# A change to a kernel

A Trainium2 kernel in raw Bass. Each change is traced through the code before it is run; then its result is given, and at the end why.

## The inputs

From the reference program:

~~~python
D_MODEL = 1024
BATCH = 1
SEQ = 256
DEPTH = 1
MEM_LEN = 256
N_MIXERS = 4
GROUP_WIDTH = D_MODEL // N_MIXERS
N_HEADS = 4
HEAD_DIM = GROUP_WIDTH // N_HEADS
GLA_KEY_DIM = HEAD_DIM // 2
GLA_LOWRANK = 16
GLA_GATE_NORM = 16.0
GDN_CONV = 4
CHUNK = 64
ROPE_BASE = 10000.0
XATTN_HEADS = 4
XATTN_HEAD_DIM = D_MODEL // XATTN_HEADS
D_FF = 2816
FFN_CONV = 3
EPS = 1e-6
IN_SPLITS = (
    GROUP_WIDTH, GROUP_WIDTH, GROUP_WIDTH, GROUP_WIDTH,
    GROUP_WIDTH, GROUP_WIDTH, GROUP_WIDTH, N_HEADS, N_HEADS, GROUP_WIDTH,
    N_HEADS * GLA_KEY_DIM, N_HEADS * GLA_KEY_DIM, GROUP_WIDTH, GLA_LOWRANK, GROUP_WIDTH,
    GROUP_WIDTH, GROUP_WIDTH, GROUP_WIDTH, GROUP_WIDTH,
)
IN_WIDTH = sum(IN_SPLITS)
DEPTH_2 = 2
GRID_W = 64
CTX_LEN = 256
D_FF_2 = 2752
N_MOD = 9
D_FOURIER = D_MODEL // 2
FOURIER_CH = 128
FOURIER_GROUPS = D_FOURIER // FOURIER_CH
D_SGU = D_MODEL // 2
SGU_CH = 128
SGU_GROUPS = D_SGU // SGU_CH
CHUNK_2 = 128
HEAD_DIM_2 = 128
N_KV_HEADS = 2
def setup_inputs(seed=0):
    out = dict(first_inputs(seed))
    for name, value in second_inputs(seed + 1).items():
        if name != "x":
            out[name + "_2"] = value
    return out
def setup_inputs(seed=0):
    import zlib
    import numpy as np
    out = dict(_drawn_inputs(seed))
    spreads = {}
    factors = {'gdn_norm_w': 8.0,
     'gla_gk_bias': 8.0,
     'gla_norm_w': 8.0,
     'hgrn_norm_w': 8.0,
     'xattn_norm_w': 8.0,
     'mem_norm_w': 8.0,
     'ffn_norm_w': 3.953,
     'final_norm_w': 2.733,
     'ctx_2': 3.536,
     'g_ffn1_2': 5.278,
     'g_mix_2': 4.672,
     'g_ffn2_2': 5.176,
     'g_v_2': 8.0,
     'b_s_2': 8.0,
     'g_q_2': 8.0,
     'g_k_2': 8.0}
    for name, (base, spread) in spreads.items():
        noise = np.random.default_rng([zlib.crc32(name.encode()), seed]).standard_normal(out[name].shape)
        drawn = base * np.exp(spread * noise) if base else spread * noise
        out[name] = __import__('jax').numpy.asarray(drawn.astype(out[name].dtype))
    for name, factor in factors.items():
        out[name] = (out[name] * factor).astype(out[name].dtype)
    return out
~~~

## The kernel

This version passes the check below. Parts that the changes do not touch are left out, as marked.

~~~python
from contextlib import ExitStack
import numpy as np
import concourse.bass as bass
from concourse import mybir
F32 = mybir.dt.float32
F32R = mybir.dt.float32r
I32 = mybir.dt.int32
ACT = mybir.ActivationFunctionType
ALU = mybir.AluOpType
AX_X = mybir.AxisListType.X
P = 128
T = 256
D = 1024
KT = D // P
SLOTS = 3
CHUNK = 2048
EPS = 1e-6
HEADS = 4
HD = 64
FF_TILES = 22
HALF = FF_TILES // 2
# ... lines 22 to 26 left out
RQ, RK, BQ, BK, BV, CQ, DQ, CK, DF, RV, CV, DI, RG, BG, CG, DG = 0, 2, 4, 6, 8, 10, 11, 13, 14, 16, 18, 20, 22, 24, 26, 28
# ... lines 28 to 65 left out
        self.bank = 2 * self.slot
def steps(job):
    return [Step(job, c) for c in range(job.n)]
def build(nc, io, plan):
# ... lines 70 to 86 left out
    with ExitStack() as ctx:
        def sb(name, shape, dt=F32, scope=ctx):
            return scope.enter_context(nc.sbuf_tensor(name, shape, dt))
        def sem(name):
            return ctx.enter_context(nc.semaphore(name))
        psum = ctx.enter_context(nc.psum_tensor("psum", [P, 8, 512], F32))
# ... lines 93 to 96 left out
        xn_hi = sb("xn_hi", [P, KT, 2 * T], F32R)
# ... lines 98 to 110 stand in the diff
        b_mod = sb("b_mod", [P, 144])
        c_in = sb("c_in", [P, KT, 2])
        c_pad = sb("c_pad", [P, KT, C_AT + 32])
        mrow = sb("mrow", [P, 256])
        X = slice(0, T)
        C = slice(T, 2 * T)
        XC = slice(0, 2 * T)
        cols = io["cols"]
        def col(name, k=0):
            return small[:, cols[name] + k:cols[name] + k + 1]
        raw_landed = [sem(f"raw_landed{s}") for s in range(SLOTS)]
# ... lines 122 to 192 left out
        def pe_token_major(pe, job, span, after_tile=None):
            for s in steps(job):
                bank_free(pe, s)
                pe.wait_ge(lo_ready, s.g + 1)
                for tt in range((span.stop - span.start) // P):
                    tok = slice(span.start + tt * P, span.start + (tt + 1) * P)
                    for k in range(KT):
                        w = slice(k * 256, (k + 1) * 256)
                        mm = three_passes(pe, psum[:, s.bank + tt // 2, (tt % 2) * 256:(tt % 2) * 256 + 256],
                                          (xn_hi[:, k, tok], xn_lo[:, k, tok]),
                                          (w_hi[:, s.slot, w], w_lo[:, s.slot, w]), k == 0, k == KT - 1)
                    if tt + 1 == (span.stop - span.start) // P:
# ... lines 205 to 212 stand in the diff
                for k in k_order:
                    w = slice((n * k_tiles + k) * P, (n * k_tiles + k + 1) * P)
                    mm = three_passes(pe, psum[:, s.bank + n, 0:T], (w_hi[:, s.slot, w], w_lo[:, s.slot, w]),
# ... lines 216 to 219 left out
        class Norm:
            made, scaled, split, squared, added = 0, 0, 0, 0, 0
# ... lines 222 to 240 left out
            def act_squares_after(self, act):
                def evac(s):
# ... lines 243 to 246 left out
                    if self.first_tile is not None and k + self.tiles == KT:
# ... lines 248 to 250 left out
                        act.activation(nrm[:, k + 1, 0:self.w], xc[:, k + 1, self.span], ACT.Square).then_inc(n_sq, 1)
                    else:
                        act.wait_ge(evacuated, s.g + 1)
                        act.activation(nrm[:, tile, 0:self.w], xc[:, tile, self.span], ACT.Square).then_inc(n_sq, 1)
                return evac
            def pool(self, pool):
                for k in range(1, KT - self.direct):
                    pool.wait_ge(n_sq, self.squared_base + k // self.tiles + 1)
                    if k > 1 or self.added_base:
                        pool.wait_ge(n_added, self.added_base + k - 1)
# ... lines 261 to 270 stand in the diff
                if self.out is None:
                    self.act_high(act, range(KT))
# ... lines 273 to 280 stand in the diff
                    for h in range(self.halves):
                        t, o = slice(h * T, (h + 1) * T), slice(self.span.start + h * T, self.span.start + (h + 1) * T)
                        if self.shift is None:
                            act.activation(xn_hi[:, k, o], nrm[:, k, t], ACT.Copy).then_inc(n_hi, 1)
                        else:
                            act.activation(xn_hi[:, k, o], self.dst(k, t), ACT.Identity, bias=self.shift(k, h)).then_inc(n_hi, 1)
            def dve(self, dve):
# ... lines 288 to 304 stand in the diff
                    if self.out is None and k and not self.pool_low:
# ... lines 306 to 308 left out
            def dve_scale(self, dve, k):
                r = rstd[:, 0:self.w]
                for h in range(self.halves):
                    t, o = slice(h * T, (h + 1) * T), slice(self.span.start + h * T, self.span.start + (h + 1) * T)
                    dve.scalar_tensor_tensor(self.dst(k, t), xc[:, k, o], self.scale(k, h), r[:, t], ALU.mult, ALU.mult).then_inc(n_scaled, 1)
            def dve_low(self, dve, k):
                dve.wait_ge(n_hi, self.split_base + (k + 1) * self.halves)
# ... lines 316 to 336 left out
        AT = {
# ... lines 338 to 342 left out
            "gdn_dve": dict(cleared=1, conv=10, rows=13, tok=14, spread=16, cums=17, difference=18, tail=19,
                            sums=20, unit=25, log_ratio=26, tokens=28, strict=34, queries=40, u0=41,
                            s1=42, rest=44, u1=45, out=46),
# ... lines 346 to 352 stand in the diff
        tensor = nc.tensor
# ... lines 354 to 363 left out
        def need(eng, name, result):
            eng.wait_ge(stage_sem[name], AT[name][result])
        def bank(b):
            return psum[:, b, :]
        def area(at, n, w=P):
            return work[:, at:at + n * w].rearrange("p (n t) -> p n t", t=w)
# ... lines 370 to 376 stand in the diff
        tril_strict = sb("tril_strict", [P, P], scope=mix)
        second_half = sb("second_half", [P, 6, HD], scope=mix)
        decay = sb("decay", [P, HEADS, T], scope=mix)
        gk_up = sb("gk_up", [P, P], scope=mix)
        gt = sb("gt", [P, 2, P], scope=mix)
# ... lines 382 to 388 stand in the diff
                sp.dma_start(MIX[name][:], io[name]).then_inc(tables_in, 16)
        UP = 16 * T
        ret_a = work[:, UP + 10 * T:UP + 16 * T].rearrange("p (h n) -> p h n", h=HEADS)
        ret_v = area(UP + 8 * T, 2, T)
        def retention_dve_angles(dve, o):
            ang, kk_ = (work[:, UP + i * T:UP + (i + 1) * T] for i in range(2))
            dve.wait_ge(tables_in, 16 * len(MIX))
            o(dve.tensor_copy(ang, pos[:, :]))
            o(dve.tensor_scalar(ang, ang, col("freq"), None, ALU.mult))
# ... lines 398 to 464 left out
        ssum, unit_tmp = area(0, 4, T), area(1024, 4, T)
        g_spread, b_spread = NT, QT
        sq4 = area(4096, 4, T)
# ... lines 468 to 479 left out
        def one_bank(b, w=P):
            return psum[:, b, :].rearrange("p (n t) -> p n t", t=w)
        def two_banks(b, w=P):
            return psum[:, b:b + 2, :].rearrange("p b (n t) -> p (b n) t", t=w)
        def newton(dve, o, y, v, tmp, result=None):
# ... lines 485 to 557 left out
        def delta_dve_difference(dve, o):
# ... lines 559 to 561 left out
            gc8 = small[:, cols["gcol"]:cols["gcol"] + 8].unsqueeze(2).to_broadcast([P, 8, P])
            o(dve.tensor_tensor(RT, two_banks(5), gc8, ALU.subtract), "difference")
# ... lines 564 to 570 stand in the diff
            qs, ks = z[:, BQ:BQ + 2, :], z[:, BK:BK + 2, :]
            o(dve.scalar_tensor_tensor(qs, qs, HD ** -0.5, sq4[:, 0:2, :], ALU.mult, ALU.mult))
            o(dve.tensor_tensor(ks, ks, sq4[:, 2:4, :], ALU.mult), "unit")
# ... lines 574 to 643 left out
        def delta_pe_rows(pe, o):
# ... lines 645 to 652 left out
            for nh in range(8):
                mm = pe.matmul(two_banks(3)[:, nh, :], b_spread[:, nh, :], ident[:, :], start=True, stop=True)
            o(mm, "beta_rows")
# ... lines 656 to 662 stand in the diff
            need(pe, "gdn_act", "q_decay")
# ... lines 664 to 728 left out
        def delta_pe_out(pe, o, h):
# ... lines 730 to 733 left out
            pe.matmul(psum[r, 2, c + P:c + T], U1[:, f], QT[:, 4 + h, :], start=True, stop=False)
# ... lines 735 to 741 stand in the diff
        KD, FD = SOFT, decay[:, 0:3, :]
        PR = [area(6400 + i * 768, 3, T) for i in range(2)]
        SD = [area(6144 + n * 1024, 8) for n in range(2)]
# ... lines 745 to 749 left out
        lv_cum, lv_exp, lv_qk, lv_pe = sem("level_cum"), sem("level_decays"), sem("level_scaled"), sem("level_scores")
        resets_set = sem("resets_set")
# ... lines 752 to 759 left out
            o(dve.tensor_scalar(U3[:, 0, :], U3[:, 0, :], 1.0 / 16.0, None, ALU.mult), "log_f")
            o(dve.tensor_scalar(z[:, CQ, :], z[:, CQ, :], (HD // 2) ** -0.5, None, ALU.mult), "scaled")
# ... lines 762 to 844 left out
        def gated_dve_out(dve, o):
# ... lines 846 to 855 left out
            dve.wait_ge(copied_act, 1)
# ... lines 857 to 865 stand in the diff
            act.wait_ge(copied_dve, 1)
            act.activation(S6[:, 4:6, :].rearrange("p b (x c) -> p b x c", c=T)[:, :, :, P:T],
                           psum[:, 4:6, :].rearrange("p b (x c) -> p b x c", c=T)[:, :, :, P:T], ACT.Copy).then_inc(copied_act, 1)
        def gated_pool_first(pool):
            pool.wait_ge(n_lo, memory.split_base + KT)
# ... lines 871 to 920 left out
# ... lines 921 to 938 stand in the diff
        def post_pe_sums(pe, i):
            pe.wait_ge(post_sq, i + 1)
            if i < 2:
# ... lines 942 to 966 stand in the diff
            dve.wait_ge(post_hi, i + 1)
            dve.tensor_tensor(xn_lo[:, pair(i), X], z[:, pair(i), :], xn_hi[:, pair(i), X].bitcast(F32), ALU.subtract).then_inc(post_lo, 1)
        at_scores, at_max, at_exp, at_norm, at_turn, at_pt, at_out, at_hi, at_lo, at_top, at_inverse = (sem(x) for x in (
# ... lines 970 to 975 left out
        class Attention:
# ... lines 977 to 1021 left out
            def act(self, act):
# ... lines 1023 to 1033 left out
                for u in range(2 * self.heads):
# ... lines 1035 to 1037 left out
                    scale = self.scale if self.scales is None else self.scales[:, u:u + 1]
                    act.activation(PROB[u % 2][:, 0:self.keys], psum[:, SCORES[u % 3], 0:self.keys], ACT.Exp, scale=scale,
                                   bias=at_col[:, u % 2:u % 2 + 1], accum_out=at_col[:, 2 + u % 2:3 + u % 2]).then_inc(at_exp, 1)
# ... lines 1041 to 1046 left out
            def dve(self, dve):
# ... lines 1048 to 1053 left out
                def row_max(u):
                    dve.wait_ge(at_scores, self.u0 + u + 1)
                    top, bias = at_col[:, 4 + u % 2:5 + u % 2], at_col[:, u % 2:u % 2 + 1]
# ... lines 1057 to 1334 left out
        half_done, half_added = sem("half_chunk_done"), sem("half_chunk_added")
        class HalfNorm(Norm):
# ... lines 1337 to 1342 left out
                Norm.squared += 1
# ... lines 1344 to 1353 stand in the diff
                    t = slice(h * T, (h + 1) * T)
# ... lines 1355 to 1376 left out
            def act_square_half(self, act, h):
                t, tile = slice(h * T, (h + 1) * T), slice(KT - self.tiles, KT)
                act.activation(nrm[:, tile, t], xc[:, tile, t], ACT.Square).then_inc(n_sq, 1)
            def act_squares_after(self, act):
                each = super().act_squares_after(act)
                def evac(s):
                    if s.c < self.job.n - 1:
                        each(s)
                    else:
                        act.activation(col("tables", self.j), col("freq"), ACT.Abs_reciprocal_sqrt)
                        act.wait_ge(half_added, self.i + 1)
                        self.act_square_half(act, 0)
# ... lines 1389 to 1396 stand in the diff
                    act.wait_ge(n_scaled, self.scaled_base + h * KT + k + 1)
                    act.activation(xn_hi[:, k, t], nrm[:, k, t], ACT.Identity, bias=self.shift(k, h)).then_inc(n_hi, 1)
            def act_rest(self, act):
# ... lines 1400 to 1403 left out
                self.act_high_half(act, 0, range(2, 5))
# ... lines 1405 to 1428 stand in the diff
            def dve_low_half(self, dve, h, k):
                t = slice(h * T, (h + 1) * T)
                dve.wait_ge(n_hi, self.split_base + h * KT + k + 1)
                dve.scalar_tensor_tensor(xn_lo[:, k, t], nrm[:, k, t], self.shift(k, h), xn_hi[:, k, t].bitcast(F32),
                                         ALU.add, ALU.subtract).then_inc(n_lo, 1)
# ... lines 1434 to 1440 left out
            def dve_last(self, dve, gate):
# ... lines 1442 to 1463 stand in the diff
                        self.dve_scaled_half(dve, 1, k)
                        self.dve_low_half(dve, 1, k - 1)
                    self.dve_low_half(dve, 1, KT - 1)
# ... lines 1467 to 1487 left out
        class ContextNorm(Norm):
            def act_squares(self, act):
                act.wait_ge(ctx_in, 16)
                act.wait_ge(n_lo, ffn.split_base + KT)
                for k in range(0, KT, self.tiles):
                    act.activation(nrm[:, k:k + self.tiles, 0:T], xc[:, k:k + self.tiles, C], ACT.Square).then_inc(n_sq, 1)
        class FinalNorm(Norm):
# ... lines 1495 to 1497 left out
            def act_squares_after(self, act):
                def evac(s):
                    act.wait_ge(evacuated, s.g + 1)
# ... lines 1501 to 1521 stand in the diff
                    for k in k_order:
# ... lines 1523 to 1534 left out
            def dve_residual(self, dve):
# ... lines 1536 to 1541 stand in the diff
            dve.scalar_tensor_tensor(joint, scales[:, 0, :, 0], D ** 0.5, w, ALU.mult, ALU.mult).then_inc(final_scale, 1)
# ... lines 1543 to 1675 left out
            def o(ins):
                nonlocal n
                n += 1
                ins.then_inc(g_dve, 1)
                dve.wait_ge(g_dve, n)
# ... lines 1681 to 1736 left out
        qk_tmp = sb("qk_tmp", [P, 12, T], scope=l1)
        v2 = sb("v2", [P, 4, T], scope=l1)
        ax_cos, ax_sin = sb("ax_cos", [P, T], scope=l1), sb("ax_sin", [P, T], scope=l1)
        ax_in, r_sq, r_sum, r_mean, r_guess, r_dve, r_unit, r_turned, r_done = (sem(x) for x in (
            "axial_in", "keys_squares", "keys_sums", "keys_mean_squares", "keys_guess", "keys_dve", "keys_unit", "qk_turned", "qk_rotated"))
        s_sq, s_sum, s_mean, s_guess, s_dve = (sem(x) for x in (
            "query_squares", "query_sums", "query_mean_squares", "query_guess", "query_scales"))
        k_mean, k_rstd = area(0, 4, T), area(4 * T, 4, T)
        keys4, keys_tmp = qk12[:, 8:12, :], qk_tmp[:, 8:12, :]
        turn_tmp = area(8 * T, 2, T)
        q_mean, q_scale, q_tmp = (work[:, 8064 + 16 * i:8080 + 16 * i] for i in range(3))
# ... lines 1748 to 1750 left out
        memory = Norm(C, lambda k, h: col("mem_norm_w", k), tiles=2, pool_low=True)
# ... lines 1752 to 1764 left out
        k1, v1, q1 = z[:, 0:8, :], z[:, 8:16, :].rearrange("p (n a) t -> p n (a t)", n=2), z[:, 16:24, :]
# ... lines 1766 to 1772 stand in the diff
        def _(sp):
            sp.dma_start(xc[:, :, X], io["x"]).then_inc(residual_in, 16)
            for name in START:
                sp.dma_start(START[name][:], io[name]).then_inc(start_in, 16)
            for at in range(len(loads)):
                load(sp, at)
                if at == SLOTS - 1:
                    sp.dma_start(xc[:, :, C], io["mem"]).then_inc(mem_in, 16)
# ... lines 1781 to 1786 left out
        def _(pe):
            pe.wait_ge(start_in, 16 * len(START))
            pe.wait_ge(set_up, 2)
            first.pe(pe)
            ret_order, delta_order, gated_order = order(pe, "ret_pe"), order(pe, "gdn_pe"), order(pe, "gat_pe")
# ... lines 1792 to 1795 left out
            pe.wait_ge(tables_in, 16 * len(MIX))
            retention_pe_turned(pe, ret_order)
# ... lines 1798 to 1804 stand in the diff
            win_pe(pe, "w_in_small", 0)
# ... lines 1806 to 1896 left out
            def turn_keys():
                pe.wait_ge(r_unit, 1)
                pe.matmul(bank(6), rot[:, :], kx, start=True, stop=True).then_inc(r_turned, 1)
            def turn_queries(n):
# ... lines 1901 to 1903 left out
                pe.matmul(bank(7 - n % 2), rot[:, :], qk12[:, 2 * n:2 * n + 2, :], start=True, stop=True).then_inc(r_turned, 1)
            def beside_queries(c):
                if c == 0:
# ... lines 1907 to 1913 stand in the diff
                    turn_queries(0)
                if c == 3:
                    turn_queries(1)
            def beside_values(tt):
# ... lines 1918 to 1921 left out
                if tt == 2:
# ... lines 1923 to 1929 stand in the diff
            pe.wait_ge(evacuated, jobs["v2"].base + 1)
            pe.wait_ge(s_mean, 1)
# ... lines 1932 to 1939 left out
        def _(act):
# ... lines 1941 to 1994 left out
            gated_order = order(act, "gat_act")
# ... lines 1996 to 2009 left out
# ... lines 2010 to 2023 stand in the diff
# ... lines 2024 to 2070 left out
        def _(dve):
# ... lines 2072 to 2077 left out
            ret_order, delta_order, gated_order = order(dve, "ret_dve"), order(dve, "gdn_dve"), order(dve, "gat_dve")
# ... lines 2079 to 2141 left out
            run_dve_spread(dve)
# ... lines 2143 to 2164 stand in the diff
            post_dve_low(dve, 3)
# ... lines 2166 to 2192 left out
            def o(ins):
                nonlocal n
                n += 1
                ins.then_inc(r_dve, 1)
                dve.wait_ge(r_dve, n)
# ... lines 2198 to 2203 left out
                dve.wait_ge(r_done, at)
# ... lines 2205 to 2211 stand in the diff
                    o(dve.tensor_tensor(keys_tmp, keys_tmp, k_mean, ALU.mult))
                    o(dve.scalar_tensor_tensor(k_rstd, keys_tmp, 1.5, k_rstd, ALU.add, ALU.mult))
                    dve.scalar_tensor_tensor(keys4, keys4, col("g_k"), k_rstd, ALU.mult, ALU.mult).then_inc(r_unit, 1)
# ... lines 2215 to 2222 left out
            run_dve(dve, jobs["v2"], None)
# ... lines 2224 to 2230 stand in the diff
            dve.tensor_tensor(q_tmp, q_tmp, q_mean, ALU.mult).then_inc(s_dve, 1)
# ... lines 2232 to 2264 left out
def shape_tables():
    f64 = np.float64
# ... lines 2267 to 2273 stand in the diff
            rot[m + 32, m] = -1.0
        else:
# ... lines 2276 to 2282 stand in the diff
    t["triu"] = i[:, None] <= i[None, :]
    t["tril_strict"] = i[:, None] > i[None, :]
# ... lines 2285 to 2299 left out
    for m in range(P):
        where = (np.arange(T) // grid_w if m < HD else np.arange(T) % grid_w).astype(np.float32)
# ... lines 2302 to 2326 left out
def kernel(**inp):
# ... lines 2328 to 2336 left out
    tables = shape_tables()
# ... lines 2338 to 2349 left out
    at = dict(zip(names, np.cumsum([0] + widths[:-1])))
# ... lines 2351 to 2374 left out
        for half in range(2):
# ... lines 2376 to 2398 left out
    def block(name, a):
        nonlocal width
        full = np.zeros((P, a.shape[1]), np.float32)
        full[:a.shape[0]] = a
        blocks.append(full)
        cols[name] = width
        width += a.shape[1]
# ... lines 2406 to 2414 left out
    block("gdn_dt", inp["gdn_dt_bias"].T)
    block("gdn_a_log", inp["gdn_a_log"].T)
    block("rate", np.zeros((P, 1)))
# ... lines 2418 to 2423 stand in the diff
            for tile in range(2):
                head_gain[i * HD:(i + 1) * HD, 2 + 2 * j + tile] = inp[name][0]
    block("head_gain", head_gain)
# ... lines 2427 to 2433 left out
    full, dn = CHUNK, HALF * P
# ... lines 2435 to 2438 left out
        for half in range(2):
# ... lines 2440 to 2448 left out
~~~

## The check

Each version is built for the chip and then run in the instruction-level simulator with its race detector on. The run must end, and the outputs must be finite and agree with the reference within bounds. A version can fail by a data race, a semaphore race, a deadlock, NaN or inf, wrong values, a read of memory that it has not written, or a refusal by the build. The simulator fills memory that was never written with NaN and refuses most reads of bytes that still belong to an earlier tile.

## Change 1, to the kernel above

~~~diff
--- before.py
+++ after.py
@@ -98,13 +98,13 @@
         xn_lo = sb("xn_lo", [P, KT, 2 * T], F32R)
         small = sb("small", [P, io["small"].shape[1]])
         ident = sb("ident", [P, P])
-        ones = sb("ones", [P, P])
+        minus = sb("minus", [P, P])
         rot = sb("rot", [P, P])
         row_sums = sb("row_sums", [P, 32])
         work = sb("work", [P, 8192])
         nrm = work[:, 0:KT * 2 * T].rearrange("p (k t) -> p k t", k=KT)
         rstd = sb("rstd", [P, 2 * T])
-        mean = sb("mean", [P, 2 * T])
+        half = sb("half", [P, 2 * T])
         mods = sb("mods", [P, 144, 2])
         gains = sb("gains", [P, 6, KT])
         scales = sb("scales", [P, 6, KT, 2])
@@ -205,8 +205,9 @@
                         mm.then_inc(chunk_done, 1)
                     elif after_tile is not None:
                         after_tile(tt)
-        n_sq, n_added, n_sum, n_mean, n_guess, n_rstd, n_scaled, n_hi, n_lo = [sem(x) for x in (
-            "norm_squares", "norm_squares_added", "norm_sums", "norm_mean", "norm_guess", "norm_rstd", "norm_scaled", "norm_hi", "norm_lo")]
+        n_sq, n_added, n_sum, n_guess, n_half, n_rstd, n_scaled, n_hi, n_lo = [sem(x) for x in (
+            "norm_squares", "norm_squares_added", "norm_sums", "norm_guess", "norm_half_squares", "norm_rstd", "norm_scaled", "norm_hi",
+            "norm_lo")]
         tile_done, tile_added = sem("first_tile_done"), sem("first_tile_added")
         def pe_tile_by_tile(pe, s, act_hi, act_lo, n_tiles, k_tiles, k_order):
             for n in range(n_tiles):
@@ -261,10 +262,10 @@
                     pool.tensor_tensor(nrm[:, 0, 0:self.w], nrm[:, 0, 0:self.w], nrm[:, k, 0:self.w], ALU.add).then_inc(n_added, 1)
             def pe(self, pe):
                 pe.wait_ge(n_added, self.added_base + KT - self.direct - 1)
-                pe.matmul(psum[:, 6, 0:self.w], ones[:, :], nrm[:, 0, 0:self.w], start=True, stop=False)
+                pe.matmul(psum[:, 6, 0:self.w], minus[:, :], nrm[:, 0, 0:self.w], start=True, stop=False)
                 for k in range(KT - self.direct, KT):
                     pe.wait_ge(n_sq, self.squared_base + k // self.tiles + 1 + (self.first_tile is not None and k == KT - 1))
-                    mm = pe.matmul(psum[:, 6, 0:self.w], ones[:, :], nrm[:, k, 0:self.w], start=False, stop=(k == KT - 1))
+                    mm = pe.matmul(psum[:, 6, 0:self.w], minus[:, :], nrm[:, k, 0:self.w], start=False, stop=(k == KT - 1))
                 mm.then_inc(n_sum, 1)
             def act_rest(self, act):
                 self.act_guess(act)
@@ -273,8 +274,10 @@
             def act_guess(self, act):
                 if not self.early_table:
                     act.activation(col("tables", self.j), col("freq"), ACT.Abs_reciprocal_sqrt)
-                act.wait_ge(n_mean, self.j + 1)
-                act.activation(rstd[:, 0:self.w], mean[:, 0:self.w], ACT.Abs_reciprocal_sqrt).then_inc(n_guess, 1)
+                act.wait_ge(n_sum, self.j + 1)
+                act.activation(rstd[:, 0:self.w], psum[:, 6, 0:self.w], ACT.Abs_reciprocal_sqrt, scale=-1.0 / D, bias=col("eps")).then_inc(n_guess, 1)
+                act.wait_ge(n_guess, self.j + 1)
+                act.activation(half[:, 0:self.w], rstd[:, 0:self.w], ACT.Square, scale=(0.5 / D) ** 0.5).then_inc(n_half, 1)
             def act_high(self, act, tiles):
                 for k in tiles:
                     act.wait_ge(n_scaled, self.scaled_base + (k + 1) * self.halves)
@@ -288,17 +291,13 @@
                 self.dve_stats(dve)
                 self.dve_scaled(dve, range(KT))
             def dve_stats(self, dve):
-                m, r, j3 = mean[:, 0:self.w], rstd[:, 0:self.w], 3 * self.j
-                tmp = work[:, 7168:7168 + self.w]
+                r, t = rstd[:, 0:self.w], half[:, 0:self.w]
                 dve.wait_ge(n_sum, self.j + 1)
-                dve.tensor_scalar(m, psum[:, 6, 0:self.w], 1.0 / D, EPS, ALU.mult, ALU.add).then_inc(n_mean, 1)
-                dve.wait_ge(n_guess, self.j + 1)
-                dve.scalar_tensor_tensor(tmp, r, -0.5, r, ALU.mult, ALU.mult).then_inc(n_rstd, 1)
-                dve.wait_ge(n_rstd, j3 + 1)
-                dve.tensor_tensor(tmp, tmp, m, ALU.mult).then_inc(n_rstd, 1)
-                dve.wait_ge(n_rstd, j3 + 2)
-                dve.scalar_tensor_tensor(r, tmp, 1.5, r, ALU.add, ALU.mult).then_inc(n_rstd, 1)
-                dve.wait_ge(n_rstd, j3 + 3)
+                dve.wait_ge(n_half, self.j + 1)
+                dve.scalar_tensor_tensor(t, psum[:, 6, 0:self.w], -D * EPS, t, ALU.add, ALU.mult).then_inc(n_rstd, 1)
+                dve.wait_ge(n_rstd, 2 * self.j + 1)
+                dve.scalar_tensor_tensor(r, t, 1.5, r, ALU.add, ALU.mult).then_inc(n_rstd, 1)
+                dve.wait_ge(n_rstd, 2 * self.j + 2)
             def dve_scaled(self, dve, tiles):
                 for k in tiles:
                     self.dve_scale(dve, k)
@@ -346,7 +345,7 @@
             "gdn_pe": dict(tok=1, cums=2, cum_rows=3, beta_rows=4, sums=5, tokens=6, kk=7, qk=8, u0=9, s1=10, w=11, u1=12,
                            out=13),
             "gat_act": dict(u=1, ln=4, key=5, gates=6, decays=8, tok=10),
-            "gat_dve": dict(u=1, log_f=3, scaled=4, out=5),
+            "gat_dve": dict(u=1, log_f=3, scaled=4),
             "gat_pe": dict(gk=1, tok=2, zero=3, out=4),
         }
         stage_sem = {name: sem(name) for name in AT}
@@ -370,7 +369,7 @@
         mix = ExitStack()
         z = sb("z", [P, Z_TILES, T], scope=mix)
         zs = sb("zs", [P, T], scope=mix)
-        headones = sb("headones", [P, P], scope=mix)
+        minus_head = sb("minus_head", [P, P], scope=mix)
         head_rows = sb("head_rows", [P, 3, 56], scope=mix)
         in_run = sb("in_run", [P, P], scope=mix)
         triu = sb("triu", [P, P], scope=mix)
@@ -382,7 +381,7 @@
         zeros = sb("zeros", [P, 2 * T], mybir.dt.bfloat16, scope=mix)
         pos = gt[:, :, :].rearrange("p n t -> p (n t)").bitcast(I32)
         s1 = sb("s1", [P, 2, HD], scope=mix)
-        MIX = dict(headones=headones, head_rows=head_rows, in_run=in_run, triu=triu, tril_strict=tril_strict, second_half=second_half,
+        MIX = dict(minus_head=minus_head, head_rows=head_rows, in_run=in_run, triu=triu, tril_strict=tril_strict, second_half=second_half,
                    decay=decay, gk_up=gk_up, pos=pos)
         def load_mixer_tables(sp):
             for name in MIX:
@@ -564,7 +563,7 @@
             o(dve.tensor_tensor(tailc, one_bank(5)[:, :, P - 1], gcol[:, 0, :], ALU.subtract), "tail")
         def delta_dve_sums(dve, o):
             need(dve, "gdn_pe", "sums")
-            o(dve.tensor_scalar(ssum, two_banks(3, T), EPS, None, ALU.add), "sums")
+            o(dve.tensor_scalar(ssum, two_banks(3, T), -1.0, EPS, ALU.mult, ALU.add), "sums")
             need(dve, "gdn_act", "rsqrt")
             newton(dve, o, sq4, ssum, unit_tmp)
         def delta_dve_unit(dve, o):
@@ -656,7 +655,7 @@
         def delta_pe_sums(pe, o):
             need(pe, "gdn_act", "beta_rows")
             for i in range(2):
-                mm = pe.matmul(bank(3 + i), headones[:, :], sq4[:, 2 * i:2 * i + 2, :], start=True, stop=True)
+                mm = pe.matmul(bank(3 + i), minus_head[:, :], sq4[:, 2 * i:2 * i + 2, :], start=True, stop=True)
             o(mm, "sums")
         def delta_pe_tokens(pe, o):
             need(pe, "gdn_dve", "unit")
@@ -735,7 +734,7 @@
             mm = pe.matmul(psum[r, 2, c + P:c + T], s1[r, h // 2, :], qg[r, h // 2, :], start=False, stop=True)
             if h == HEADS - 1:
                 o(mm, "out")
-        Q3, K3, V4, O4 = z[:, CQ:CQ + 3, :], z[:, CK:CK + 3, :], z[:, CV:CV + 4, :], z[:, 4:8, :]
+        Q3, K3, V4 = z[:, CQ:CQ + 3, :], z[:, CK:CK + 3, :], z[:, CV:CV + 4, :]
         E3, C3, QK = area(0, 3, T), area(2304, 3, T), area(4096, 3, T)
         U3, SOFT = xc[:, 0:3, C], xc[:, 3:6, C]
         S6 = area(3072, 6, 2 * T)
@@ -857,9 +856,6 @@
             dve.tensor_tensor(S6[:, four, 0:P], psum[:, four, 0:P], SD[0][:, 0:4, :], ALU.add).then_inc(copied_dve, 1)
             dve.tensor_tensor(S6[:, four, T:T + P], psum[:, four, T:T + P], SD[1][:, 0:4, :], ALU.add).then_inc(copied_dve, 1)
             dve.tensor_tensor(swapped(S6), swapped(psum), quads(SD[1][:, 4:8, :]), ALU.add).then_inc(copied_dve, 1)
-        def gated_dve_copy(dve, o):
-            need(dve, "gat_pe", "out")
-            o(dve.tensor_copy(O4, two_banks(0, T)), "out")
         def gated_act_out(act):
             act.wait_ge(lv_pe, len(LEVELS))
             act.activation(S6[:, 0:4, P:T], psum[:, 0:4, P:T], ACT.Copy).then_inc(copied_act, 1)
@@ -921,18 +917,28 @@
         ctx_in = sem("ctx_in")
         post_hi, post_lo = sem("mixed_hi"), sem("mixed_lo")
         OSQ = [area(at, 2, T) for at in (768, 1792, 3072, 4608)]
-        OSUM = [area(at, 2, T) for at in (1280, 0, 3584, 5120)]
-        OTMP = [area(at, 2, T) for at in (2304, 2304, 4096, 5632)]
-        post_sq, post_sum, post_mean, post_guess, post_step, post_gated, post_scaled = (sem(x) for x in (
-            "mixed_squares", "mixed_sums", "mixed_mean", "mixed_guess", "mixed_newton", "mixed_gated", "mixed_scaled"))
+        OSUM = [area(1280, 2, T)]
+        OHALF = [area(at, 2, T) for at in (2304, 0, 4096, 5632)]
+        NEWTON_AT, ROOT_AT = (1, 3, 5, 6), (2, 4, 7, 8)
+        post_sq, post_sum, post_mean, post_half, post_guess, post_step, post_gated, post_scaled = (sem(x) for x in (
+            "mixed_squares", "mixed_sums", "mixed_mean", "mixed_half_squares", "mixed_guess", "mixed_newton", "mixed_gated", "mixed_scaled"))
         POST = [6, 6] + [b for b in range(2, 6) if b // 2 != jobs["w_out"].base % SLOTS]
         def pair(i):
             return slice(2 * i, 2 * i + 2)
+        def mixed(i):
+            return z[:, pair(i), :] if i < 2 else one_bank(i - 2, T)
         def post_act_squares(act, i):
-            act.activation(OSQ[i], z[:, pair(i), :], ACT.Square).then_inc(post_sq, 1)
+            act.activation(OSQ[i], mixed(i), ACT.Square).then_inc(post_sq, 1)
         def post_act_guess(act, i):
-            act.wait_ge(post_mean, i + 1)
-            act.activation(OSQ[i], OSUM[i], ACT.Abs_reciprocal_sqrt).then_inc(post_guess, 1)
+            if i == 0:
+                act.wait_ge(post_mean, 1)
+                act.activation(OSQ[0], OSUM[0], ACT.Abs_reciprocal_sqrt).then_inc(post_guess, 1)
+            else:
+                act.wait_ge(post_sum, i + 1)
+                act.activation(OSQ[i], one_bank(POST[i], T), ACT.Abs_reciprocal_sqrt, scale=-1.0 / HD, bias=col("eps")).then_inc(post_guess, 1)
+        def post_act_half(act, i):
+            act.wait_ge(post_guess, i + 1)
+            act.activation(OHALF[i], OSQ[i], ACT.Square, scale=(0.5 / HD if i else 0.5) ** 0.5).then_inc(post_half, 1)
         def post_act_high(act, i):
             act.wait_ge(post_scaled, i + 1)
             act.activation(xn_hi[:, pair(i), X], z[:, pair(i), :], ACT.Copy).then_inc(post_hi, 1)
@@ -942,25 +948,30 @@
                 pe.wait_ge(run_spread, 2)
             if i == 1:
                 pe.wait_ge(post_mean, 1)
-            pe.matmul(bank(POST[i]), headones[:, :], OSQ[i], start=True, stop=True).then_inc(post_sum, 1)
+            pe.matmul(bank(POST[i]), minus_head[:, :], OSQ[i], start=True, stop=True).then_inc(post_sum, 1)
         def post_dve_gated(dve, i):
             need(dve, "gat_act", "gates")
-            dve.wait_ge(post_sq, i + 1)
+            if i < 2:
+                dve.wait_ge(post_sq, i + 1)
+            else:
+                need(dve, "gat_pe", "out")
             for k in range(2 * i, 2 * i + 2):
-                dve.scalar_tensor_tensor(z[:, k, :], z[:, k, :], col("head_gain", k), z[:, RG + k, :], ALU.mult, ALU.mult).then_inc(post_gated, 1)
-        def post_dve_mean(dve, i):
-            dve.wait_ge(post_sum, i + 1)
-            dve.tensor_scalar(OSUM[i], one_bank(POST[i], T), 1.0 / HD, EPS, ALU.mult, ALU.add).then_inc(post_mean, 1)
+                dve.scalar_tensor_tensor(z[:, k, :], mixed(i)[:, k % 2, :], col("head_gain", k), z[:, RG + k, :], ALU.mult, ALU.mult).then_inc(post_gated, 1)
+        def post_dve_mean(dve):
+            dve.wait_ge(post_sum, 1)
+            dve.tensor_scalar(OSUM[0], one_bank(POST[0], T), -1.0 / HD, EPS, ALU.mult, ALU.add).then_inc(post_mean, 1)
+        def post_dve_newton(dve, i):
+            dve.wait_ge(post_half, i + 1)
+            if i == 0:
+                dve.scalar_tensor_tensor(OHALF[0], OHALF[0], -1.0, OSUM[0], ALU.mult, ALU.mult).then_inc(post_step, 1)
+            else:
+                dve.wait_ge(post_sum, i + 1)
+                dve.scalar_tensor_tensor(OHALF[i], one_bank(POST[i], T), -HD * EPS, OHALF[i], ALU.add, ALU.mult).then_inc(post_step, 1)
         def post_dve_scaled(dve, i):
-            y, v, tmp = OSQ[i], OSUM[i], OTMP[i]
-            dve.wait_ge(post_guess, i + 1)
-            dve.scalar_tensor_tensor(tmp, y, -0.5, y, ALU.mult, ALU.mult).then_inc(post_step, 1)
-            dve.wait_ge(post_mean, i + 1)
-            dve.wait_ge(post_step, 3 * i + 1)
-            dve.tensor_tensor(tmp, tmp, v, ALU.mult).then_inc(post_step, 1)
-            dve.wait_ge(post_step, 3 * i + 2)
-            dve.scalar_tensor_tensor(y, tmp, 1.5, y, ALU.add, ALU.mult).then_inc(post_step, 1)
-            dve.wait_ge(post_step, 3 * i + 3)
+            y = OSQ[i]
+            dve.wait_ge(post_step, NEWTON_AT[i])
+            dve.scalar_tensor_tensor(y, OHALF[i], 1.5, y, ALU.add, ALU.mult).then_inc(post_step, 1)
+            dve.wait_ge(post_step, ROOT_AT[i])
             dve.wait_ge(post_gated, 2 * i + 2)
             dve.tensor_tensor(z[:, pair(i), :], z[:, pair(i), :], y, ALU.mult).then_inc(post_scaled, 1)
         def post_dve_low(dve, i):
@@ -1344,10 +1355,10 @@
             def pe_sums(self, pe, h):
                 t = slice(h * T, (h + 1) * T)
                 pe.wait_ge(n_added, self.added_base + KT - self.direct - 1)
-                pe.matmul(psum[:, 6, t], ones[:, :], nrm[:, 0, t], start=True, stop=False)
+                pe.matmul(psum[:, 6, t], minus[:, :], nrm[:, 0, t], start=True, stop=False)
                 pe.wait_ge(n_sq, self.squared_base + KT // self.tiles + h)
                 for k in range(KT - self.direct, KT):
-                    mm = pe.matmul(psum[:, 6, t], ones[:, :], nrm[:, k, t], start=False, stop=(k == KT - 1))
+                    mm = pe.matmul(psum[:, 6, t], minus[:, :], nrm[:, k, t], start=False, stop=(k == KT - 1))
                 mm.then_inc(n_sum, 1)
             def pe_last(self, pe, s, act_hi, act_lo, n_tiles, k_tiles, k_order):
                 for h in range(2):
@@ -1389,8 +1400,10 @@
                 return evac
             def act_guess_half(self, act, h):
                 t = slice(h * T, (h + 1) * T)
-                act.wait_ge(n_mean, self.j + h + 1)
-                act.activation(rstd[:, t], mean[:, t], ACT.Abs_reciprocal_sqrt).then_inc(n_guess, 1)
+                act.wait_ge(n_sum, self.j + h + 1)
+                act.activation(rstd[:, t], psum[:, 6, t], ACT.Abs_reciprocal_sqrt, scale=-1.0 / D, bias=col("eps")).then_inc(n_guess, 1)
+                act.wait_ge(n_guess, self.j + h + 1)
+                act.activation(half[:, t], rstd[:, t], ACT.Square, scale=(0.5 / D) ** 0.5).then_inc(n_half, 1)
             def act_high_half(self, act, h, tiles):
                 t = slice(h * T, (h + 1) * T)
                 for k in tiles:
@@ -1405,24 +1418,16 @@
                 self.act_guess_half(act, 1)
                 self.act_high_half(act, 0, range(5, KT))
                 self.act_high_half(act, 1, range(KT))
-            def dve_mean(self, dve, h):
-                t = slice(h * T, (h + 1) * T)
-                dve.wait_ge(n_sum, self.j + h + 1)
-                dve.tensor_scalar(mean[:, t], psum[:, 6, t], 1.0 / D, EPS, ALU.mult, ALU.add).then_inc(n_mean, 1)
             def dve_newton(self, dve, h, step):
                 t = slice(h * T, (h + 1) * T)
-                m, r, tmp = mean[:, t], rstd[:, t], work[:, 7168 + h * T:7168 + (h + 1) * T]
-                at = 3 * (self.j + h) + step
                 if step == 0:
-                    dve.wait_ge(n_guess, self.j + h + 1)
-                    dve.scalar_tensor_tensor(tmp, r, -0.5, r, ALU.mult, ALU.mult).then_inc(n_rstd, 1)
-                elif step == 1:
-                    dve.wait_ge(n_rstd, at)
-                    dve.tensor_tensor(tmp, tmp, m, ALU.mult).then_inc(n_rstd, 1)
+                    dve.wait_ge(n_sum, self.j + h + 1)
+                    dve.wait_ge(n_half, self.j + h + 1)
+                    dve.scalar_tensor_tensor(half[:, t], psum[:, 6, t], -D * EPS, half[:, t], ALU.add, ALU.mult).then_inc(n_rstd, 1)
                 else:
-                    dve.wait_ge(n_rstd, at)
-                    dve.scalar_tensor_tensor(r, tmp, 1.5, r, ALU.add, ALU.mult).then_inc(n_rstd, 1)
-                    dve.wait_ge(n_rstd, at + 1)
+                    dve.wait_ge(n_rstd, 2 * (self.j + h) + 1)
+                    dve.scalar_tensor_tensor(rstd[:, t], half[:, t], 1.5, rstd[:, t], ALU.add, ALU.mult).then_inc(n_rstd, 1)
+                    dve.wait_ge(n_rstd, 2 * (self.j + h) + 2)
             def dve_scaled_half(self, dve, h, k):
                 t = slice(h * T, (h + 1) * T)
                 dve.scalar_tensor_tensor(nrm[:, k, t], xc[:, k, t], self.scale(k, h), rstd[:, t], ALU.mult, ALU.mult).then_inc(n_scaled, 1)
@@ -1442,22 +1447,18 @@
                 def evac(s):
                     dve.wait_ge(half_done, self.i + 1)
                     self.dve_add_half(dve, s, gate, 0).then_inc(half_added, 1)
-                    self.dve_mean(dve, 0)
-                    for step in range(3):
+                    for step in range(2):
                         self.dve_newton(dve, 0, step)
                     self.dve_scaled_half(dve, 0, 0)
                     self.dve_scaled_half(dve, 0, 1)
                     self.dve_low_half(dve, 0, 0)
                     dve.wait_ge(chunk_done, s.g + 1)
                     self.dve_add_half(dve, s, gate, 1).then_inc(evacuated, 1)
-                    for k in range(2, 5):
+                    for k in range(2, KT):
                         self.dve_scaled_half(dve, 0, k)
                         self.dve_low_half(dve, 0, k - 1)
-                    self.dve_mean(dve, 1)
-                    for k in range(5, KT):
-                        self.dve_scaled_half(dve, 0, k)
-                        self.dve_low_half(dve, 0, k - 1)
-                        self.dve_newton(dve, 1, k - 5)
+                        if k >= KT - 2:
+                            self.dve_newton(dve, 1, k - (KT - 2))
                     self.dve_low_half(dve, 0, KT - 1)
                     self.dve_scaled_half(dve, 1, 0)
                     for k in range(1, KT):
@@ -1501,21 +1502,24 @@
                     act.activation(nrm[:, s.c, 0:T], xc[:, s.c, X], ACT.Square, scale=col("final_norm_w", s.c)).then_inc(final_sq, 1)
                     act.activation(nrm[:, s.c, T:2 * T], xc[:, s.c, X], ACT.Square).then_inc(n_sq, 1)
                 return evac
+            def act_guess(self, act):
+                act.activation(col("tables", self.j), col("freq"), ACT.Abs_reciprocal_sqrt)
+                act.wait_ge(final_mean, 2)
+                act.activation(rstd[:, :], final_means, ACT.Abs_reciprocal_sqrt).then_inc(n_guess, 1)
+                act.wait_ge(n_guess, self.j + 1)
+                act.activation(half[:, :], rstd[:, :], ACT.Square, scale=0.5 ** 0.5).then_inc(n_half, 1)
             def dve_stats(self, dve):
-                m, r, j3 = mean[:, :], rstd[:, :], 3 * self.j
-                tmp = work[:, 7168:7168 + 2 * T]
+                m, r, t = final_means, rstd[:, :], half[:, :]
                 dve.wait_ge(n_sum, self.j + 1)
-                dve.tensor_scalar(m[:, C], psum[:, 6, C], 1.0 / D, EPS, ALU.mult, ALU.add).then_inc(final_mean, 1)
+                dve.tensor_scalar(m[:, C], psum[:, 6, C], -1.0 / D, EPS, ALU.mult, ALU.add).then_inc(final_mean, 1)
                 dve.wait_ge(final_mean, 1)
-                dve.scalar_tensor_tensor(m[:, X], m[:, C], D * EPS, psum[:, 6, X], ALU.mult, ALU.add).then_inc(n_mean, 1)
-                dve.wait_ge(n_mean, self.j + 1)
-                dve.wait_ge(n_guess, self.j + 1)
-                dve.scalar_tensor_tensor(tmp, r, -0.5, r, ALU.mult, ALU.mult).then_inc(n_rstd, 1)
-                dve.wait_ge(n_rstd, j3 + 1)
-                dve.tensor_tensor(tmp, tmp, m, ALU.mult).then_inc(n_rstd, 1)
-                dve.wait_ge(n_rstd, j3 + 2)
-                dve.scalar_tensor_tensor(r, tmp, 1.5, r, ALU.add, ALU.mult).then_inc(n_rstd, 1)
-                dve.wait_ge(n_rstd, j3 + 3)
+                dve.scalar_tensor_tensor(m[:, X], m[:, C], D * EPS, psum[:, 6, X], ALU.mult, ALU.subtract).then_inc(final_mean, 1)
+                dve.wait_ge(final_mean, 2)
+                dve.wait_ge(n_half, self.j + 1)
+                dve.scalar_tensor_tensor(t, t, -1.0, m, ALU.mult, ALU.mult).then_inc(n_rstd, 1)
+                dve.wait_ge(n_rstd, 2 * self.j + 1)
+                dve.scalar_tensor_tensor(r, t, 1.5, r, ALU.add, ALU.mult).then_inc(n_rstd, 1)
+                dve.wait_ge(n_rstd, 2 * self.j + 2)
             def pe_first(self, pe, s, act_hi, act_lo, n_tiles, k_tiles, k_order):
                 pe.wait_ge(n_lo, n20c.split_base + KT)
                 for h, t in ((1, C), (0, X)):
@@ -1536,6 +1540,7 @@
                 for k in range(KT):
                     dve.scalar_tensor_tensor(xc[:, k, X], xc[:, k, X], col("final_norm_w", k), rstd[:, C], ALU.mult, ALU.mult).then_inc(final_x, 1)
         final_sq, final_mean, final_x, final_scale = (sem(x) for x in ("final_squares", "final_mean", "final_residual", "final_scale"))
+        final_means = work[:, 7168:7168 + 2 * T]
         joint = small[:, cols["joint"]:cols["joint"] + KT]
         def final_gains(dve):
             w = small[:, cols["final_norm_w"]:cols["final_norm_w"] + KT]
@@ -1766,7 +1771,7 @@
         att1 = Attention(4, 2, T, lambda h, i: q1[:, 2 * h + i, :], lambda h, i: k1[:, 2 * h + i, :], lambda h, j: v1[:, j, h * T:(h + 1) * T])
         att2 = Attention(8, 1, 2 * T, lambda h, i: qk12[:, h, :], lambda h, i: k_all[:, h // 4, :], lambda h, j: v2[:, j, (h // 4) * P:(h // 4 + 1) * P],
                          q_scale, lambda pe, h: pe.wait_ge(r_done, 2 + h // 2))
-        START = dict(small=small, ident=ident, ones=ones, rot=rot, row_sums=row_sums, gains=gains, b_mod=b_mod, c_in=c_in)
+        START = dict(small=small, ident=ident, minus=minus, rot=rot, row_sums=row_sums, gains=gains, b_mod=b_mod, c_in=c_in)
         residual_in, mem_in, out_in, set_up = sem("residual_in"), sem("mem_in"), sem("out_stored"), sem("constants_set")
         block = ctx.enter_context(nc.Block())
         @block.sync
@@ -1798,7 +1803,7 @@
             retention_pe_values(pe, ret_order)
             win_pe(pe, "w_in_d", 0)
             def scores():
-                pe.wait_ge(n_mean, memory.j + 1)
+                pe.wait_ge(n_rstd, 2 * memory.j + 1)
                 retention_pe_scores(pe, ret_order)
             win_pe(pe, "w_in_d", 1, midway=scores)
             win_pe(pe, "w_in_d", 2, midway=lambda: retention_pe_out(pe, ret_order))
@@ -1907,7 +1912,7 @@
                     pe.wait_ge(r_sq, 1)
                     pe.wait_ge(mod_taken, 5)
                     for j in range(2):
-                        mm = pe.matmul(bank(6 + j), ones[:, :], keys_tmp[:, 2 * j:2 * j + 2, :], start=True, stop=True)
+                        mm = pe.matmul(bank(6 + j), minus[:, :], keys_tmp[:, 2 * j:2 * j + 2, :], start=True, stop=True)
                     mm.then_inc(r_sum, 1)
                 if c == 2:
                     turn_keys()
@@ -1923,7 +1928,7 @@
                     pe.wait_ge(s_sq, 4)
                     pe.wait_ge(r_done, 4)
                     for u in range(16):
-                        mm = pe.matmul(psum[:, 7, u:u + 1], qk_tmp[:, u // 2, u % 2 * P:u % 2 * P + P], ones[:, 0:1], start=True, stop=True)
+                        mm = pe.matmul(psum[:, 7, u:u + 1], qk_tmp[:, u // 2, u % 2 * P:u % 2 * P + P], minus[:, 0:1], start=True, stop=True)
                     mm.then_inc(s_sum, 1)
             pe_feature_major(pe, jobs["q2"], xn_hi, xn_lo, X, after_chunk=beside_queries)
             pe_token_major(pe, jobs["v2"], XC, beside_values)
@@ -2010,14 +2015,18 @@
             post_act_guess(act, 0)
             post_act_guess(act, 1)
             gated_act_out(act)
+            post_act_half(act, 0)
+            post_act_half(act, 1)
             post_act_high(act, 0)
-            need(act, "gat_dve", "out")
+            need(act, "gat_pe", "out")
             act.dma_start(xc[:, :, C], io["ctx"]).then_inc(ctx_in, 16)
             post_act_squares(act, 2)
             post_act_squares(act, 3)
+            post_act_guess(act, 2)
+            post_act_half(act, 2)
             post_act_high(act, 1)
-            post_act_guess(act, 2)
             post_act_guess(act, 3)
+            post_act_half(act, 3)
             post_act_high(act, 2)
             post_act_high(act, 3)
             run_act(act, jobs["w_out"], cross.act_squares_after(act))
@@ -2143,22 +2152,22 @@
             post_dve_gated(dve, 0)
             level_dve_sums(dve, 2)
             level_dve_scaled(dve, 2)
-            post_dve_mean(dve, 0)
+            post_dve_mean(dve)
             level_dve_sums(dve, 3)
             level_dve_scaled(dve, 3)
             post_dve_gated(dve, 1)
             dve.wait_ge(lv_qk, 2 * len(LEVELS))
-            post_dve_mean(dve, 1)
             gated_dve_out(dve, gated_order)
+            post_dve_newton(dve, 0)
             post_dve_scaled(dve, 0)
-            gated_dve_copy(dve, gated_order)
+            post_dve_newton(dve, 1)
             post_dve_scaled(dve, 1)
             post_dve_low(dve, 0)
             post_dve_gated(dve, 2)
             post_dve_low(dve, 1)
             post_dve_gated(dve, 3)
-            post_dve_mean(dve, 2)
-            post_dve_mean(dve, 3)
+            post_dve_newton(dve, 2)
+            post_dve_newton(dve, 3)
             post_dve_scaled(dve, 2)
             post_dve_scaled(dve, 3)
             post_dve_low(dve, 2)
@@ -2205,7 +2214,7 @@
             def queries(s):
                 if s.c == 0:
                     dve.wait_ge(r_sum, 1)
-                    dve.tensor_scalar(k_mean, psum[:, 6:8, :].rearrange("p b (n t) -> p (b n) t", t=T), 1.0 / P, EPS, ALU.mult, ALU.add).then_inc(r_mean, 1)
+                    dve.tensor_scalar(k_mean, psum[:, 6:8, :].rearrange("p b (n t) -> p (b n) t", t=T), -1.0 / P, EPS, ALU.mult, ALU.add).then_inc(r_mean, 1)
                 if s.c == 1:
                     dve.wait_ge(r_guess, 1)
                     o(dve.scalar_tensor_tensor(keys_tmp, k_rstd, -0.5, k_rstd, ALU.mult, ALU.mult))
@@ -2224,7 +2233,7 @@
             for i in range(1, 4):
                 turned(qk12[:, 2 * i:2 * i + 2, :], 7 - i % 2, 2 + i)
             dve.wait_ge(s_sum, 1)
-            dve.tensor_scalar(q_mean, psum[:, 7, 0:16], 1.0 / P, EPS, ALU.mult, ALU.add).then_inc(s_mean, 1)
+            dve.tensor_scalar(q_mean, psum[:, 7, 0:16], -1.0 / P, EPS, ALU.mult, ALU.add).then_inc(s_mean, 1)
             dve.wait_ge(s_guess, 1)
             dve.scalar_tensor_tensor(q_tmp, q_scale, -0.5, q_scale, ALU.mult, ALU.mult).then_inc(s_dve, 1)
             dve.wait_ge(s_dve, 1)
@@ -2267,7 +2276,7 @@
     i = np.arange(P)
     t = {}
     t["ident"] = np.eye(P)
-    t["ones"] = np.ones((P, P))
+    t["minus"] = -np.ones((P, P))
     rot = np.zeros((P, P))
     for m in range(P):
         if m % 64 < 32:
@@ -2276,7 +2285,7 @@
             rot[m - 32, m] = 1.0
     t["rot"] = rot
     t["row_sums"] = i[:, None] % 32 == np.arange(32)[None, :]
-    t["headones"] = (i[:, None] // HD == i[None, :] // HD)
+    t["minus_head"] = np.where(i[:, None] // HD == i[None, :] // HD, -1.0, 0.0)
     t["head_rows"] = np.zeros((P, 3, 56))
     t["head_rows"][:, :, 24:32] = np.stack([i[:, None] // w + first == np.arange(8)[None, :] for w, first in ((32, 0), (HD, 4), (HD, 6))], 1)
     t["in_run"] = (i[:, None] // RUN == i[None, :] // RUN) & (i[:, None] <= i[None, :])
@@ -2418,6 +2427,7 @@
     block("gk_bias", inp["gla_gk_bias"].T)
     block("freq", tables["freq"])
     block("tables", np.zeros((P, 16)))
+    block("eps", np.full((P, 1), EPS))
     head_gain = np.ones((P, 8), np.float32)
     for j, name in enumerate(("gdn_norm_w", "gla_norm_w", "hgrn_norm_w")):
         for i in range(2):
~~~

### Trace

1. Hunks in order.
 - `ones`→`minus` and `mean`→`half`: same shapes.
 - `n_mean` goes, `n_half` comes.
 - `Norm.pe`, `act_guess`, `dve_stats`: bank 6 now holds minus the sum; ACT reads it directly.
 - `AT["gat_dve"]` loses `out`; `headones`→`minus_head`; delta sums take scale -1.
 - `O4` and `gated_dve_copy` go.
 - Post stage: `OHALF`, `post_half`, `NEWTON_AT`, `ROOT_AT`; pairs 2 and 3 come straight from banks 0 and 1.
 - `HalfNorm`: two Newton steps, half 1 at k = 6 and 7.
 - `FinalNorm`: `final_means` in `work[7168:7680]`, own `act_guess`.
 - `scores` waits on `n_rstd`.
 - Key and query sums take -1/P.
 - ACT and DVE orders change; host tables change and an `eps` column is added.

2. Norm arithmetic. Bank 6 holds -S. The guess is 1/sqrt(|S/D + eps|), from `scale=-1.0 / D, bias=col("eps")`. Square with `scale=(0.5 / D) ** 0.5` gives 0.5·r²/D. DVE forms (-S - D·EPS)·0.5·r²/D = -0.5·m·r², then (that + 1.5)·r. The old value is recovered. ACT can read PSUM, and the DVE op has one PSUM tensor input.

3. Norm ordering. Can ACT and DVE read bank 6 together? ACT reads it after `n_sum`; the Square waits `n_guess` and raises `n_half`; DVE waits `n_half, self.j + 1`. The reads are ordered. Counts for j = 0: `n_rstd` 1 then 2; for j = 1: 3 then 4. These match 2j+1 and 2j+2.

4. Does `scores` free bank 6 in time? It waits `n_rstd, 2 * memory.j + 1`, raised by the instruction that last reads bank 6, itself after ACT's read. The release is sufficient. It now also depends on ACT reaching the memory guess; ACT's order there is left out, so no cycle can be asserted.

5. HalfNorm. Half 0: `dve_newton` steps 0 and 1, the second waiting on the first, then `dve_add_half(dve, s, gate, 1).then_inc(evacuated, 1)`. `pe_sums` for h = 1 waits for the square of half 1, which needs those residuals, so PE's write into bank 6 follows both reads of half 0. Trips: k = 2 scales 2 and lows 1; k = 5 scales 5 and lows 4; k = 6 scales 6 and lows 5, then Newton step 0 of half 1; k = 7 takes step 1. Could k = 6 deadlock? `dve_low_half(0, 5)` needs ACT's high tile 5, which follows `act_guess_half(act, 1)`. That guess needs only `n_sum`, so no wait there points back to DVE's k = 6. `half[:, t]` for h = 1 is separate from h = 0.

6. FinalNorm. `m[:, C]` = S/D + EPS; `m[:, X]` = m·D·EPS - (-S) keeps the old plus sign. `final_mean` reaches 2 before ACT reads `final_means`; `half` = 0.5·r², then -half·m, then +1.5 times r. Addresses 7168 to 7680 were already the old `tmp` here. Each dependent step carries its wait.

7. Post counters. DVE order is newton 0, scaled 0, newton 1, scaled 1, newton 2, newton 3, scaled 2, scaled 3, so `post_step` runs 1 to 8. `NEWTON_AT` 1, 3, 5, 6 and `ROOT_AT` 2, 4, 7, 8 agree. ACT order gives `post_half` 1, 2, 3, 4. `newton(3)` needs `post_half` 4; ACT reaches it after `post_act_high(1)`, which needs `post_scaled` 2, already issued by DVE. No cycle shows.

8. Post memory. `OHALF[1]` covers 0 to 512 and overlaps `E3`; `OHALF[0]` at 2304 overlaps `C3`. ACT writes them after `gated_act_out`, which waits `lv_pe, len(LEVELS)`; DVE's printed level work precedes that. `OHALF[2]` and `OHALF[3]` lie in S6, 3072 to 6144, and are written after `need(act, "gat_pe", "out")`. No printed line shows a clash; part of the level code is left out.

9. Post banks. Bank 6 for pair 1: guess by ACT, then `post_half`, then DVE newton; ordered. Banks 0 and 1: could `w_out` overwrite them early? `POST` excludes the slot of `w_out` from banks 2 to 5, which suggests slot 1 or 2; the base itself is left out, so this is not decided.

10. Do ACT and DVE read bank 0 together for pair 2? ACT: `post_act_high(act, 0)`, `need(act, "gat_pe", "out")`, then `post_act_squares(act, 2)` reading `one_bank(0, T)`. DVE: `post_dve_low(dve, 0)`, which waits `post_hi` 1, then `post_dve_gated(dve, 2)`, which for i = 2 skips `post_sq` and does `need(dve, "gat_pe", "out")`. Its operand `mixed(i)[:, k % 2, :]` is bank 0 for k = 4 and 5. `post_hi` 1 is raised before the ACT square. No DVE increment precedes ACT's square as a waited event for this read, and none follows it before DVE's. The two reads cover the same partitions and are unordered.

11. Does a read against a read matter? The Trainium skill's PSUM page states that ScalarE-read with VectorE-read on one bank and quadrant raises `PSUM_COLLISION` and returns wrong data. The kernel also guards this: `gated_act_out` reads columns P:T of banks 0 to 3 while DVE reads 0:P there only after `dve.wait_ge(copied_act, 1)`, although those printed outputs are disjoint. In the old code DVE alone read banks 0 and 1, through `gated_dve_copy`, and ACT squared the copy in `z`.

12. Pair 3, bank 1. DVE's `post_dve_gated(dve, 3)` follows `post_dve_low(dve, 1)`, which waits `post_hi` 2. ACT raises that in `post_act_high(act, 1)`, after squares 3 in its strict FIFO; no completion semaphore of squares 3 is waited on by DVE there. The wait for `post_hi` 2 covers squares 3 all the same, so pair 3 has no such gap.

13. Remaining places. `minus[:, 0:1]` gives negative query sums, undone by -1/P; the keys likewise. `delta_dve_sums` turns -S into S + EPS. The `eps` block fills all 128 partitions and enters with `small`.

14. Weighing. Arithmetic and counts close. The fault left is bank 0: ACT's square of pair 2 beside DVE's gating of pair 2, with the `post_sq` wait dropped. DVE may usually arrive later, but nothing makes it do so. The forecast is a PSUM bank conflict reported as a data race; the doubt is whether the detector counts two reads.

Verdict before the run: it fails with a data race (chance of passing: 42 in 100).

### Result

The version failed with a data race.

~~~text
PsumBankConflict: PSUM bank conflict (core 0): Activation READ(psum) and the earlier DVE READ(psum) both use PSUM bank 0, partitions 0-31, and nothing orders them: the earlier instruction is DVE instruction #219 and engine Activation is only synchronized with DVE instructions through #213.
Prior Instruction I-16967 : DVE TensorScalarPtr out=[dt.float32@z_set+1280:[[7680, 128], [1, 256]]] in=[dt.float32@psum_set+256:[[4096, 128], [1, 256]], dt.float32@small_set+231:[[280, 128], [1, 1]], dt.float32@z_set+6912:[[7680, 128], [1, 256]]] op0=AluOpType.mult reverse0=False op1=AluOpType.mult reverse1=False apply_transpose=False is_tensor_scalar_addr=False is_scalar_tensor_tensor=True is_tensor_tensor_scan=False negate_second_output=False  update:S[mixed_gated]++1
Current Instruction I-14450 : ACT Activation out=[dt.float32@work_set+3072:[[8192, 128], [1, 512]]] in=[dt.float32@psum_set:[[4096, 128], [1, 512]], 0, 1, 0] func=ActivationFunctionType.Square  update:S[mixed_squares]++1
~~~

## Trying a fix

Step 10 found it. The earlier DVE READ, #219, writes `z_set+1280`, tile 5 of pair 2; the ACT Square writes `work_set+3072`, `OSQ[2]`. ACT is synchronized only through #213. Every pair needs its `post_sq` wait back before gating.

~~~diff
--- before.py
+++ after.py
@@ -952,7 +952,6 @@
         def post_dve_gated(dve, i):
             need(dve, "gat_act", "gates")
-            if i < 2:
-                dve.wait_ge(post_sq, i + 1)
-            else:
+            dve.wait_ge(post_sq, i + 1)
+            if i >= 2:
                 need(dve, "gat_pe", "out")
             for k in range(2 * i, 2 * i + 2):
~~~

DVE now reads bank 0 after count 3 and bank 1 after count 4 of `post_sq`. ACT reaches both squares needing only `post_scaled` 1 and the PE result, which precede the gating, so no cycle appears and no count changes. The remaining risk is a hidden fault later, chiefly `w_out` taking banks 0 and 1 if its left-out base gives slot 0. A pass is the likelier outcome. Chance of passing: 77 in 100.

The patched version passed the check.

The run confirms the restored order for pair 2 and reports no deadlock; the patched version was not run on a chip. It cures the fault, and gives up only the overlap of gating with squares for pair 2. "Every pair needs its `post_sq` wait back" is false: pairs 0 and 1 kept it, and pair 3 is covered by the wait for `post_hi` 2. "Needing only `post_scaled` 1" omits earlier waits of ACT, among them `copied_dve` 1, which DVE raises before that gating. The `w_out` doubt was a guess at left-out lines.

## Why change 1 failed

The deciding rule is the Trainium skill's PSUM page: two engines may not access one bank and quadrant at once, reads against reads included. It measured wrong data and an error on trn2 for overlapping ScalarE and VectorE reads, so on a chip the run could report that error and read wrong values whenever the two overlap (not run).

In the passing kernel DVE copied the banks into `z`, and ACT squared `z` after `need(act, "gat_dve", "out")`.

The trace in hindsight. The forecast was right, and step 10 decided it. Step 11 overstates: "In the old code DVE alone read banks 0 and 1" is false, since the old `gated_act_out` also reads `psum[:, 0:4, P:T]`; it holds only for the finished mix.

The result settles step 14's doubt whether the detector counts two reads: it does. Step 12's pair 3 was not reported, and it was ordered in the failing version: `post_dve_low(dve, 1)` waits `post_hi` 2, which ACT raises after squares 3; the patched version also waits `post_sq` 4 for it.

Step 9 left `w_out`'s slot open, and steps 4 and 8 rest partly on left-out lines. Step 5 gives a false reason for bank 6: in `pe_sums` the first matmul into `psum[:, 6, t]` stands before `pe.wait_ge(n_sq, ...)`, so the wait for the square of half 1 does not hold back that write; what orders it after the reads of half 0 is not printed.

To carry over. Where two engines access one PSUM bank in the same quadrant, even only to read, look for a chain of waits that orders the two accesses. A change that drops a PSUM-to-SBUF copy can make such a pair. A shared wait on the producing matmul does not order its readers.
